# A change to a kernel

A Trainium2 kernel in raw Bass. Each change is traced through the code before it is run; then its result is given, and at the end why.

## The inputs

From the reference program:

~~~python
D_MODEL = 1024
BATCH = 1
SEQ = 512
DEPTH = 1
CHUNK = 64
HEAD_DIM = 64
D_MIX = D_MODEL
LRU_WIDTH = D_MIX // 2
LRU_BLOCKS = LRU_WIDTH // HEAD_DIM
LRU_BLOCK_DIM = LRU_WIDTH // LRU_BLOCKS
CONV_WIDTH = 4
LRU_C = 8.0
SWA_HEADS = D_MIX // 4 // HEAD_DIM
SWA_KV_HEADS = max(SWA_HEADS // 2, 1)
SWA_GROUP = SWA_HEADS // SWA_KV_HEADS
SWA_WIDTH = SWA_HEADS * HEAD_DIM
WINDOW = 128
SWA_NW = WINDOW // CHUNK
SB_HEADS = D_MIX // 4 // HEAD_DIM
SB_WIDTH = SB_HEADS * HEAD_DIM
SB_BLOCK = 128
SPLIT_SIZES = (LRU_WIDTH, LRU_WIDTH, SWA_WIDTH, SWA_KV_HEADS * HEAD_DIM, SWA_KV_HEADS * HEAD_DIM, SB_WIDTH, SB_WIDTH, SB_WIDTH)
PROJ_WIDTH = sum(SPLIT_SIZES)
NUM_BUCKETS = 32
MAX_DISTANCE = 128
N_EXPERTS = 32
TOP_K = 4
D_EXPERT = D_MODEL
SWIGLU_ALPHA = 1.702
SWIGLU_LIMIT = 7.0
MOE_BLOCK = 256
DN_ALPHA = (2 * DEPTH) ** 0.25
DN_BETA = (8 * DEPTH) ** -0.25
LN_EPS = 1e-5
RMS_EPS = 1e-6
kernel_name = 'hybrid_lru_swa_stickbreak_moe_deepnorm'
def setup_inputs(seed: int = 0) -> dict:
    key = jax.random.key(seed)
    k = jax.random.split(key, 32)
    L, D = DEPTH, D_MODEL
    def nrm(i, shape, scale):
        return scale * jax.random.normal(k[i], shape, jnp.float32)
    u = jax.random.uniform(k[31], (L, LRU_WIDTH), jnp.float32, 0.9, 0.999)
    a0 = u ** (1.0 / LRU_C)
    lru_lambda = jnp.log(a0) - jnp.log1p(-a0)
    return {
        'x': nrm(0, (BATCH, SEQ, D), 1.0),
        'ln_in_g': 1.0 + nrm(1, (D,), 0.02),
        'ln_in_b': nrm(2, (D,), 0.02),
        'rel_bias': nrm(3, (NUM_BUCKETS, SWA_HEADS), 0.5),
        'w_in': nrm(4, (L, D, PROJ_WIDTH), D ** -0.5),
        'b_in': nrm(5, (L, PROJ_WIDTH), 0.01),
        'conv_w': nrm(6, (L, CONV_WIDTH, LRU_WIDTH), CONV_WIDTH ** -0.5),
        'conv_b': nrm(7, (L, LRU_WIDTH), 0.01),
        'w_rg_a': nrm(8, (L, LRU_BLOCKS, LRU_BLOCK_DIM, LRU_BLOCK_DIM), LRU_BLOCK_DIM ** -0.5),
        'b_rg_a': nrm(9, (L, LRU_WIDTH), 0.01),
        'w_rg_x': nrm(10, (L, LRU_BLOCKS, LRU_BLOCK_DIM, LRU_BLOCK_DIM), LRU_BLOCK_DIM ** -0.5),
        'b_rg_x': nrm(11, (L, LRU_WIDTH), 0.01),
        'lru_lambda': lru_lambda,
        'sinks': nrm(12, (L, SWA_HEADS), 0.5),
        'grp_gain': 1.0 + nrm(13, (L, D_MIX), 0.02),
        'w_out': nrm(14, (L, D_MIX, D), DN_BETA * D_MIX ** -0.5),
        'b_out': nrm(15, (L, D), 0.01),
        'ln1_g': 1.0 + nrm(16, (L, D), 0.02),
        'ln1_b': nrm(17, (L, D), 0.02),
        'w_router': nrm(18, (L, D, N_EXPERTS), D ** -0.5),
        'b_router': nrm(19, (L, N_EXPERTS), 0.01),
        'w_exp_in': nrm(20, (L, N_EXPERTS, D, 2 * D_EXPERT), D ** -0.5),
        'b_exp_in': nrm(21, (L, N_EXPERTS, 2 * D_EXPERT), 0.01),
        'w_exp_out': nrm(22, (L, N_EXPERTS, D_EXPERT, D), DN_BETA * D_EXPERT ** -0.5),
        'b_exp_out': nrm(23, (L, N_EXPERTS, D), 0.01),
        'ln2_g': 1.0 + nrm(24, (L, D), 0.02),
        'ln2_b': nrm(25, (L, D), 0.02),
    }
def setup_inputs(seed=0):
    import zlib
    import numpy as np
    out = dict(_drawn_inputs(seed))
    spreads = {}
    factors = {'b_rg_a': 24.066,
     'b_rg_x': 8.0,
     'sinks': 7.746,
     'grp_gain': 3.163,
     'b_out': 3.976,
     'b_router': 3.049,
     'b_exp_in': 8.0,
     'b_exp_out': 8.0,
     'ln2_g': 8.094,
     'ln2_b': 7.99}
    for name, (base, spread) in spreads.items():
        noise = np.random.default_rng([zlib.crc32(name.encode()), seed]).standard_normal(out[name].shape)
        drawn = base * np.exp(spread * noise) if base else spread * noise
        out[name] = jnp.asarray(drawn.astype(out[name].dtype))
    for name, factor in factors.items():
        out[name] = (out[name] * factor).astype(out[name].dtype)
    return out
~~~

## The kernel

This version passes the check below. Parts that the changes do not touch are left out, as marked.

~~~python
import math
from contextlib import ExitStack
import concourse.bass as bass
import numpy as np
from concourse import mybir
F32 = mybir.dt.float32
F32R = mybir.dt.float32r
BF16 = mybir.dt.bfloat16
I32 = mybir.dt.int32
ALU = mybir.AluOpType
ACT = mybir.ActivationFunctionType
AX = mybir.AxisListType
P = 128
SEQ = 512
D = 1024
NT = SEQ // P
KD = D // P
LRU_TILES = 4
CHUNK = 64
NCH = SEQ // CHUNK
BKT = 32
NREL = 192
E = 32
TOPK = 4
F = 1024
SLOTS = 128
ALPHA_DN = 2.0 ** 0.25
LN_EPS = 1e-5
RMS_EPS = 1e-6
SW_ALPHA = 1.702
SW_LIMIT = 7.0
NEG = -1e30
MORE_PER_EXPERT = SEQ // SLOTS - 1
def most_over():
    best = 0
    for k in range(1, MORE_PER_EXPERT + 1):
        n = min(E, SEQ * TOPK // (SLOTS * k + 1))
        left = min(SEQ * TOPK - n * (SLOTS * k + 1), SEQ) if n < E else 0
        best = max(best, n * k + max(left - 1, 0) // SLOTS)
    return best
OVER = most_over()
RAW = 6
PARTS = 3
AHEAD = PARTS - 1
CW = 2048
MIX_CHUNKS = 13
IN_CHUNKS = KD
OUT_CHUNKS = KD // 2
EXP_CHUNKS = IN_CHUNKS + OUT_CHUNKS
WIN_ORDER = [6, 7, 8, 4, 5, 0, 1, 2, 3]
C_ID = 0
C_TRI = C_ID + P
C_STRICT = C_TRI + P
C_ONES = C_STRICT + P
C_IOTA = C_ONES + P
C_REL = C_IOTA + P
C_ESEL = C_REL + NREL
C_EIOTA = C_ESEL + E + 1
C_TOK = C_EIOTA + E
C_DUMP = C_TOK + NT
C_PART = C_DUMP + 1
NCONST = C_PART + 1
V_BIN = 0
V_CONVW = 18
V_CONVB = V_CONVW + 16
V_BA = V_CONVB + 4
V_BX = V_BA + 4
V_LAM = V_BX + 4
V_GAIN = V_LAM + 4
V_SINK = V_GAIN + 8
V_LNG = V_SINK + 2
V_LNB = V_LNG + KD
NVEC = V_LNB + KD
KEYS = [512, 384, 256, 128]
KOFF = [0, 512, 896, 1152]
KALL = 1280
def t5_buckets():
    rel = np.arange(NREL) - (P - 1)
    nb = BKT // 2
    exact = nb // 2
    n = np.abs(rel)
    nf = np.maximum(n, 1).astype(np.float32)
    large = exact + (
        np.log(nf / np.float32(exact)) / np.float32(math.log(P / exact)) * np.float32(nb - exact)
    ).astype(np.int32)
    large = np.minimum(large, nb - 1)
    return np.where(rel > 0, nb, 0) + np.where(n < exact, n, large)
def is_first(v):
    return isinstance(v, int) and v == 0
def constant_table():
    c = np.zeros((P, NCONST), np.float32)
    p, f = np.arange(P)[:, None], np.arange(P)[None, :]
    c[:, C_ID:C_ID + P] = p == f
    c[:, C_TRI:C_TRI + P] = p >= f
    c[:, C_STRICT:C_STRICT + P] = p < f
    c[:, C_ONES:C_ONES + P] = 1
    c[:, C_IOTA:C_IOTA + P] = f
    c[:BKT, C_REL:C_REL + NREL] = t5_buckets()[None, :] == np.arange(BKT)[:, None]
    c[:3 * E, C_ESEL:C_ESEL + E] = (np.arange(3 * E) % E)[:, None] == np.arange(E)[None, :]
    c[:, C_EIOTA:C_EIOTA + E] = E - np.arange(E)[None, :]
    c[:, C_TOK:C_TOK + NT] = p + P * np.arange(NT)[None, :]
    c[:, C_DUMP] = SEQ + np.arange(P)
    c[:, C_PART] = np.arange(P)
    return c
JOBS = ["bq0", "bq1", "bk0", "bk1", "bv0", "bv1", "sq0", "sq1", "sk", "sv",
        "x0", "x1", "x2", "x3", "g0", "g1", "g2", "g3"] + [f"r{c}" for c in range(8)]
JOB = {name: n for n, name in enumerate(JOBS)}
STEPS = [("job", "bq0"), ("job", "bq1"), ("job", "bk0"), ("job", "bk1"), ("job", "bv0"), ("job", "bv1"),
         ("z", 0), ("job", "sq0"), ("job", "sq1"), ("s", 0), ("job", "sk"), ("a", 0),
         ("z", 1), ("job", "sv"), ("job", "x0"), ("s", 1), ("job", "x1"), ("a", 1),
         ("z", 2), ("job", "x2"), ("s", 2), ("job", "x3"), ("a", 2),
         ("z", 3), ("job", "g0"), ("s", 3), ("job", "g1"), ("a", 3),
         ("window", 0), ("job", "g2"), ("job", "g3")]
def hybrid_layer(nc, t, out, dbg=None):
    ctx = ExitStack()
    with ctx:
        def sem(name):
            return ctx.enter_context(nc.semaphore(name))
        def sb(name, shape, dt=F32, where=ctx):
            return where.enter_context(nc.sbuf_tensor(name, shape, dt))
        def dram(name, shape, dt=F32):
            return nc.dram_tensor(name, shape, dt, kind="Internal").ap()
        h1_dram = dram("h1_dram", [SEQ, D])
        acc_dram = dram("acc_dram", [SEQ + P, D])
        rel_dram = dram("rel_dram", [4, CHUNK, NREL])
        psum = ctx.enter_context(nc.psum_tensor("banks", [P, 8, 512], F32))
        cst = sb("cst", [P, NCONST])
        vec = sb("vec", [P, NVEC])
        raw = sb("raw", [P, RAW, CW])
        bias_parts = sb("bias_parts", [3 * E, 3 * F], BF16)
        rank = sb("rank", [P, NT, E + 1])
        gate = sb("gate", [P, NT, E + 1])
        count = sb("count", [P, E])
        gain_b = sb("gain_b", [P, D])
        shift_b = sb("shift_b", [P, D])
        ident = cst[:, C_ID:C_ID + P]
        tri = cst[:, C_TRI:C_TRI + P]
        strict = cst[:, C_STRICT:C_STRICT + P]
        ones = cst[:, C_ONES:C_ONES + P]
        mix = ExitStack()
        def mb(name, shape, dt=F32):
            return sb(name, shape, dt, mix)
        x = mb("x", [P, NT, D])
        hT = mb("hT", [P, KD, SEQ])
        y = mb("y", [P, KD, SEQ])
        conv_in = mb("conv_in", [P, LRU_TILES, SEQ + 3])
        xc = mb("xc", [P, LRU_TILES, SEQ])
        sbq = mb("sbq", [P, 4, SEQ])
        sbk = mb("sbk", [P, 2, SEQ])
        vpad = mb("vpad", [P, NT, 4, P])
        qbd = mb("qbd", [P, 2, NCH, P])
        kdup = mb("kdup", [P, 2, CHUNK + SEQ])
        vdup = mb("vdup", [P, NT, 2, P])
        vshift = mb("vshift", [P, NT, 2, P])
        zl = mb("zl", [P, 2, KALL])
        z, lg = zl[:, 0, :], zl[:, 1, :]
        wrg = mb("wrg", [P, LRU_TILES, 2, P])
        bout_b = mb("bout_b", [P, D])
        vrow = mb("vrow", [1, 384])
        relb = mb("relb", [BKT, 4])
        rel_sb = mb("rel_sb", [4, NREL])
        band = mb("band", [P, 2, P])
        band0 = mb("band0", [P, 2, P])
        tmp = mb("tmp", [P, SEQ])
        stats = mb("stats", [P, NT, 2, 6])
        mv = mb("mv", [P, NT, 2])
        rstd = mb("rstd", [P, NT])
        q8 = mb("q8", [P, 4])
        half_b = mb("half_b", [P, 8])
        sp_a = mb("sp_a", [P, 4])
        sp_b = mb("sp_b", [P, 4])
        sp_c = mb("sp_c", [P, 4])
        sp_d = mb("sp_d", [P, 4])
        pos_hs = mb("pos_hs", [P, 4])
        neg_hs = mb("neg_hs", [P, 4])
        mx = mb("mx", [P, 16])
        nmx = mb("nmx", [P, 16])
        psums = mb("psums", [P, 16])
        esink = mb("esink", [P, 16])
        w_rt = mb("w_rt", [P, KD, E])
        b_rt = mb("b_rt", [1, E])
        left = mb("left", [P, NT, E])
        hot = mb("hot", [P, NT, E])
        cand = mb("cand", [P, NT, E])
        pick = mb("pick", [P, TOPK, NT, E])
        top = mb("top", [P, NT, TOPK])
        best = mb("best", [P, NT])
        gsum = mb("gsum", [P, NT])
        prob = vpad[:, :, :, :].rearrange("p a b c -> p (a b) c")
        probT = sbq[:, :, :].rearrange("p a (b c) -> p (a b) c", c=P)
        t_a, t_x = hT[:, 0:4, :], hT[:, 4:8, :]
        rinv = qbd[:, :, :, :].rearrange("p a b c -> p (a b c)")[:, 0:3 * SEQ].rearrange("p (g s) -> p g s", g=3)
        squares = [conv_in[:, c, 0:SEQ] for c in range(4)]
        squares += [vshift[:, 2 * c:2 * c + 2, :, :].rearrange("p a b c -> p (a b c)") for c in range(2)]
        squares += [sbk[:, c, :] for c in range(2)]
        scaled = hT[:, :, :].rearrange("p k s -> p (k s)").rearrange("p (i d) -> p i d", i=NT)
        scaled_pad = xc[:, 0:2, :].rearrange("p a b -> p (a b)")
        h1T = y
        bsrc = zl[0:3 * E, :, :].rearrange("p a b -> p (a b)")[:, 0:3 * F // 2]
        x_in = [sem(f"x_in{i}") for i in range(NT)]
        cst_in = sem("cst_in")
        param_in = sem("param_in")
        rel_in = sem("rel_in")
        rel_ready, rel_copied, rel_out = sem("rel_ready"), sem("rel_copied"), sem("rel_out")
        band_in = sem("band_in")
        band_ready = sem("band_ready")
        zeroed = sem("zeroed")
        var_ready, std_ready, xn_ready = sem("var_ready"), sem("std_ready"), sem("xn_ready")
        hT_ready, hT_copied = sem("hT_ready"), sem("hT_copied")
        res_ready = sem("res_ready")
        raw_in = [sem(f"raw_in{s}") for s in range(RAW)]
        small_ready = sem("small_ready")
        sp_exp, sp_e = sem("sp_exp"), sem("sp_e")
        job_ready, job_copied = sem("job_ready"), sem("job_copied")
        z_ready, z_logs = sem("z_ready"), sem("z_logs")
        sp_ready = sem("sp_ready")
        sums_ready, sums_used = sem("sums_ready"), sem("sums_used")
        w_exp, w_ready = sem("w_exp"), sem("w_ready")
        av_ready, av_copied = sem("av_ready"), sem("av_copied")
        kdup_ready, vshift_ready = sem("kdup_ready"), sem("vshift_ready")
        conv_ready = sem("conv_ready")
        win_ready, win_max, win_exp, win_prob = sem("win_ready"), sem("win_max"), sem("win_exp"), sem("win_prob")
        pT_ready, pT_copied = sem("pT_ready"), sem("pT_copied")
        wo_ready, wo_copied = sem("wo_ready"), sem("wo_copied")
        lru_exp, lru_om, lru_sqrt, lru_out = sem("lru_exp"), sem("lru_om"), sem("lru_sqrt"), sem("lru_out")
        y_sq, ss_ready, ms_ready, rms_ready, yn_ready = (
            sem("y_sq"), sem("ss_ready"), sem("ms_ready"), sem("rms_ready"), sem("yn_ready"))
        out_ready, out_added = sem("out_ready"), sem("out_added")
        var1_ready, std1_ready, h1_ready = sem("var1_ready"), sem("std1_ready"), sem("h1_ready")
        ln1_in = sem("ln1_in")
        bsrc_in, bparts_ready, bsrc_free = sem("bsrc_in"), sem("bparts_ready"), sem("bsrc_free")
        dbg_out = sem("dbg_out")
        h1_out = sem("h1_out")
        acc_scaled, acc_out = sem("acc_scaled"), sem("acc_out")
        h1T_ready, h1T_copied = sem("h1T_ready"), sem("h1T_copied")
        rt_in, rt_ready = sem("rt_in"), sem("rt_ready")
        top_ready, top_exp, hot_ready, rank_sums = sem("top_ready"), sem("top_exp"), sem("hot_ready"), sem("rank_sums")
        lo_done = sem("lo_done")
        def wide(v):
            return bass.AP(tensor=v.tensor, offset=v.offset, ap=[[0, P], [1, D]])
        w_in, w_out = t["w_in"], t["w_out"]
        def mixer_chunk(g):
            if g < 9:
                src, c = w_in, WIN_ORDER[g]
            else:
                src, c = w_out, g - 9
            return src[:, 256 * c:256 * c + 256].rearrange("(k p) n -> p k n", p=P)
        def stream(turn, c0):
            return c0 + EXP_CHUNKS * turn
        def raw_full(turn, c0):
            return 16 * ((MIX_CHUNKS + c0) // RAW + 1) + 16 * (EXP_CHUNKS // RAW) * turn
        def mixer_raw(g):
            return raw[:, g % RAW, :].rearrange("p (k n) -> p k n", k=KD)
        with mix, nc.Block() as block:
# ... lines 255 to 282 left out
            def _(act):
# ... lines 284 to 423 left out
                for h in range(2):
                    if h:
                        act.wait_ge(bsrc_free, 1)
                    for m in range(3):
                        lo, hi = (0, 1536) if h == 0 else (1536, 3072)
                        for name, a, b in (("b_exp_in", 0, 2 * F), ("b_exp_out", 2 * F, 3 * F)):
                            u, v = max(lo, a), min(hi, b)
                            if u < v:
                                act.dma_start(bsrc[E * m:E * m + E, u - lo:v - lo], t[name][:, u - a:v - a])\
# ... lines 433 to 699 left out
            def _(pe):
# ... lines 701 to 743 left out
                def logits(h):
                    pe.wait_ge(job_copied, JOB["bk1"] + 1)
                    if h:
                        pe.wait_ge(sums_used, h)
                    else:
                        pe.wait_ge(rel_copied, 1)
                    for b in range(NT):
                        o = psum[:, 4 + min(b, 2), (256 if b == 3 else 0):(256 if b == 3 else 0) + KEYS[b]]
                        last = pe.matmul(o, sbk[:, h // 2, P * b:P * b + P], sbq[:, h, P * b:SEQ], start=True, stop=True)
                    last.then_inc(z_ready, 1)
                def suffix_sums(h):
                    pe.wait_ge(sp_ready, h + 1)
                    for j in range(NT):
                        base = 256 if j == 3 else 0
                        for b in range(j, NT):
                            o = psum[:, 4 + min(j, 2), base + P * (b - j):base + P * (b - j) + KEYS[b]]
                            last = pe.matmul(o, tri if b == j else ones, lg[:, KOFF[b]:KOFF[b] + KEYS[b]],
                                             start=(b == j), stop=(b == NT - 1))
                    last.then_inc(sums_ready, 1)
                def values(h):
                    pe.wait_ge(w_ready, h + 1)
                    pe.wait_ge(job_copied, JOB["bv1"] + 1)
                    if h == 2:
                        pe.wait_ge(av_copied, 1)
                    for b in range(NT):
                        last = pe.matmul(psum[:, 7, P * b:SEQ], vpad[:, b, h, :], z[:, KOFF[b]:KOFF[b] + KEYS[b]],
                                         start=(h % 2 == 0 and b == 0), stop=(h % 2 == 1 and b == NT - 1))
                    if h % 2:
                        last.then_inc(av_ready, 1)
# ... lines 773 to 852 left out
        def eb(name, shape, dt=F32):
            return sb(name, shape, dt, ex)
        hi = eb("hi", [P, PARTS, CW], F32R)
        lo = eb("lo", [P, PARTS, CW], F32R)
        xg = eb("xg", [P, D])
        x_hi = eb("x_hi", [P, KD, SLOTS], F32R)
# ... lines 859 to 893 left out
        MAIN = EXP_CHUNKS * E
        def begins(e):
            return IN_CHUNKS + EXP_CHUNKS * (e - 1)
        with ex, nc.Block() as block:
            @block.sync
            def _(sp):
                def load(src, turn, c0):
                    s = (MIX_CHUNKS + c0) % RAW
                    dst = raw[:, s, :]
                    if len(src.shape) == 3:
                        dst = dst.rearrange("p (k n) -> p k n", k=2)
                    sp.wait_ge(lo_done, stream(turn, c0) - (RAW - 1))
                    sp.dma_start(dst, src).then_inc(raw_in[s], 16)
                def first_matrix(e, c):
                    return t["w_exp_in"][e, P * c:P * c + P, :]
                def second_matrix(e, c):
                    return t["w_exp_out"][e, 2 * P * c:2 * P * c + 2 * P, :].rearrange("(k p) n -> p k n", p=P)
                def rows(w, e, r0, n):
                    return w[bass.ds(e, 1), r0:r0 + n, :].rearrange("a r n -> (a r) n")
                for q in range(RAW, IN_CHUNKS):
                    load(first_matrix(0, q), 0, q)
                with sp.Fori(1, E) as i:
                    for c in range(EXP_CHUNKS):
                        if c < IN_CHUNKS:
                            load(rows(t["w_exp_in"], i, P * c, P), i - 1, begins(1) + c)
                        else:
                            k = c - IN_CHUNKS
                            src = rows(t["w_exp_out"], i - 1, 2 * P * k, 2 * P).rearrange("(k p) n -> p k n", p=P)
                            load(src, i - 1, begins(1) + c)
                for c in range(OUT_CHUNKS):
                    load(second_matrix(E - 1, c), 0, begins(E) + c)
                sp.wait_ge(scattered, 16 * E)
# ... lines 926 to 940 left out
            def _(act):
                def part(turn, c0):
                    g = MIX_CHUNKS + c0
                    act.wait_ge(raw_in[g % RAW], raw_full(turn, c0))
                    if c0 >= PARTS:
                        act.wait_ge(chunk_used, stream(turn, c0) - (PARTS - 1))
                    act.activation(hi[:, c0 % PARTS, :], raw[:, g % RAW, :], ACT.Copy).then_inc(hi_done, 1)
                def x_part(v):
                    act.wait_ge(xT_ready, v + 1)
                    act.activation(x_hi[:, :, :], psum[:, 6:8, :].rearrange("p a (b s) -> p (a b) s", s=SLOTS),
                                   ACT.Copy).then_inc(x_hi_done, 1)
                def a_part(v):
                    act.wait_ge(aT_ready, v + 1)
                    act.activation(a_hi[:, :, :], psum[:, 6:8, :].rearrange("p a (b s) -> p (a b) s", s=SLOTS),
                                   ACT.Copy).then_inc(a_hi_done, 1)
                def sigmoid(v):
                    act.wait_ge(glu_ready, v + 1)
                    act.activation(sig[:, :], glu[:, :], ACT.Sigmoid, scale=SW_ALPHA).then_inc(sig_ready, 1)
                def scale_y(v, col):
                    act.wait_ge(y_ready, v + 1)
                    act.wait_ge(scattered, 16 * v)
                    act.activation(ye[:, :].rearrange("p (a n) -> p a n", a=2), psum[:, 4:6, :], ACT.Copy,
                                   scale=slot_gate[:, col:col + 1]).then_inc(y_scaled, 1)
                x_part(0)
                for q in range(IN_CHUNKS + AHEAD):
                    if q == IN_CHUNKS:
                        sigmoid(0)
# ... lines 968 to 970 left out
                with act.Fori(1, E) as i:
                    for c in range(AHEAD, IN_CHUNKS + AHEAD):
                        part(i - 1, begins(1) + c)
                    sigmoid(i)
                    x_part(i + 1)
                    for c in range(IN_CHUNKS + AHEAD, EXP_CHUNKS + AHEAD):
                        part(i - 1, begins(1) + c)
                    scale_y(i - 1, 2)
                    a_part(i)
                for c in range(AHEAD, OUT_CHUNKS):
                    part(0, begins(E) + c)
                scale_y(E - 1, 1)
# ... lines 983 to 997 left out
                def held():
                    pool.sem_inc(pool_steps, 1)
# ... lines 1000 to 1014 left out
                def gather(v):
                    pool.wait_ge(slots_ready, v + 1)
                    if not is_first(v):
                        pool.wait_ge(xT_ready, v)
                        held()
                    pool.indirect_dma_start(xg[:, :], None, h1_dram,
                                            bass.IndirectOffsetOnAxis(ap=src_row[:, 0:1], axis=0)).then_inc(gathered, 16)
                def bias_rows(dst, e, signal):
                    held()
                    col = cst[0:3 * E, bass.ds(C_ESEL + e, 1)]
                    pool.tensor_copy(dst[:, :], col.broadcast_to([3 * E, SLOTS])).then_inc(signal, 1)
                def scatter(v, col):
                    pool.wait_ge(y_scaled, v + 1)
                    pool.wait_ge(scattered, 16 * v)
                    held()
                    pool.indirect_dma_start(acc_dram, bass.IndirectOffsetOnAxis(ap=dst_row[:, col:col + 1], axis=0),
                                            ye[:, :], None, compute_op=ALU.add).then_inc(scattered, 16)
# ... lines 1032 to 1067 left out
            def _(dve):
                def part(turn, c0):
                    g = MIX_CHUNKS + c0
                    dve.wait_ge(hi_done, stream(turn, c0) + 1)
                    if c0 >= PARTS:
                        dve.wait_ge(chunk_used, stream(turn, c0) - (PARTS - 1))
                    dve.tensor_tensor(lo[:, c0 % PARTS, :], raw[:, g % RAW, :], hi[:, c0 % PARTS, :].bitcast(F32),
                                      ALU.subtract).then_inc(lo_done, 1)
                def slots(v):
# ... lines 1077 to 1097 left out
                def x_part(v):
                    dve.wait_ge(x_hi_done, v + 1)
                    dve.tensor_tensor(x_lo[:, :, :], psum[:, 6:8, :].rearrange("p a (b s) -> p (a b) s", s=SLOTS),
                                      x_hi[:, :, :].bitcast(F32), ALU.subtract).then_inc(x_lo_done, 1)
                def a_part(v):
                    dve.wait_ge(a_hi_done, v + 1)
                    dve.tensor_tensor(a_lo[:, :, :], psum[:, 6:8, :].rearrange("p a (b s) -> p (a b) s", s=SLOTS),
                                      a_hi[:, :, :].bitcast(F32), ALU.subtract).then_inc(a_lo_done, 1)
                def swiglu(v):
                    dve.wait_ge(hidden_ready, v + 1)
                    dve.tensor_scalar(glu[:, :].rearrange("p (a n) -> p a n", a=2), psum[:, 0:2, :], SW_LIMIT, None,
                                      ALU.min).then_inc(glu_ready, 1)
                    dve.tensor_scalar(lin[:, :].rearrange("p (a n) -> p a n", a=2), psum[:, 2:4, :], SW_LIMIT, -SW_LIMIT,
                                      ALU.min, ALU.max)
                    dve.drain()
                    dve.scalar_tensor_tensor(lin[:, :], lin[:, :], 1.0, glu[:, :], ALU.add, ALU.mult)
                    dve.drain()
                    dve.wait_ge(sig_ready, v + 1)
                    dve.tensor_tensor(lin[:, :], lin[:, :], sig[:, :], ALU.mult).then_inc(act_ready, 1)
# ... lines 1117 to 1162 left out
                x_part(0)
                for q in range(IN_CHUNKS + AHEAD):
                    if q == 4:
                        slots(1)
# ... lines 1167 to 1171 left out
                with dve.Fori(1, E) as i:
                    for c in range(AHEAD, IN_CHUNKS + AHEAD):
                        if c == 5:
                            slots(i + 1)
                        part(i - 1, begins(1) + c)
                    swiglu(i)
                    x_part(i + 1)
                    for c in range(IN_CHUNKS + AHEAD, EXP_CHUNKS + AHEAD):
                        part(i - 1, begins(1) + c)
                    a_part(i)
                for c in range(AHEAD, OUT_CHUNKS):
                    part(0, begins(E) + c)
                dve.wait_ge(over_ready, 1)
# ... lines 1185 to 1198 left out
            def _(pe):
                def pick(v):
                    pe.wait_ge(sel_ready, v + 1)
                    if not is_first(v):
                        pe.wait_ge(slots_ready, v)
                    for i in range(NT):
                        last = pe.matmul(psum[:, 4, 0:3], sel[:, i, :], tok[:, i, :], start=(i == 0), stop=(i == NT - 1))
                    last.then_inc(slots_picked, 1)
                def turn_x(v):
                    pe.wait_ge(gathered, 16 * (v + 1))
                    for k in range(KD):
                        last = pe.transpose(psum[:, 6 + k // 4, P * (k % 4):P * (k % 4) + P], xg[:, P * k:P * k + P], ident)
                    last.then_inc(xT_ready, 1)
                def turn_act(v):
                    pe.wait_ge(act_ready, v + 1)
                    for k in range(KD):
                        last = pe.transpose(psum[:, 6 + k // 4, P * (k % 4):P * (k % 4) + P], lin[:, P * k:P * k + P], ident)
                    last.then_inc(aT_ready, 1)
                def products(turn, c0, bank, banks, steps, s_hi, s_lo, k0, first):
                    pe.wait_ge(hi_done, stream(turn, c0) + 1)
                    pe.wait_ge(lo_done, stream(turn, c0) + 1)
                    w_hi, w_lo = hi[:, c0 % PARTS, :], lo[:, c0 % PARTS, :]
                    for m in range(steps):
                        k = k0 + m
                        for s, w, new in ((s_hi, w_hi, True), (s_hi, w_lo, False), (s_lo, w_hi, False)):
                            for n in range(banks):
                                at = 512 * (banks * m + n)
                                last = pe.matmul(psum[:, bank + n, :], s[:, k, :], w[:, at:at + 512],
                                                 start=(first and m == 0 and new), stop=False)
                    last.then_inc(chunk_used, 1)
# ... lines 1229 to 1244 left out
                def second_product(v, turn, c0):
                    pe.wait_ge(a_hi_done, v + 1)
                    pe.wait_ge(a_lo_done, v + 1)
                    if not is_first(v):
                        pe.wait_ge(y_scaled, v)
                    for c in range(OUT_CHUNKS):
                        products(turn, c0 + c, 4, 2, 2, a_hi, a_lo, 2 * c, c == 0)
                    pe.wait_ge(bias_out_ready, v + 1)
                    for n in range(2):
                        last = pe.matmul(psum[:, 4 + n, :], bias_out[:, :],
                                         bias_parts[:, 2 * F + 512 * n:2 * F + 512 * n + 512], start=False, stop=True)
                    last.then_inc(y_ready, 1)
# ... lines 1257 to 1297 left out
            def _(sp):
                for i in range(NT):
                    sp.dma_start(s[:, i, :], acc_dram[P * i:P * i + P, :]).then_inc(sum_in[i], 16)
                for i in range(NT):
                    sp.wait_ge(shifted, i + 1)
                    sp.dma_start(out[P * i:P * i + P, :], s[:, i, :]).then_inc(out_done, 16)
                sp.wait_ge(out_done, 16 * NT)
            @block.scalar
            def _(act):
                act.dma_start(gain2[:, :], wide(t["ln2_g"])).then_inc(ln2_in, 16)
                act.dma_start(shift2[:, :], wide(t["ln2_b"])).then_inc(ln2_in, 16)
                act.wait_ge(var2_ready, 1)
                act.activation(rstd2[:, :], rstd2[:, :], ACT.Sqrt).then_inc(std2_ready, 1)
# ... lines 1311 to 1331 left out
def kernel(**inputs):
    from concourse import bacc
    from concourse.bass_utils import run_bass_kernel_spmd
    nc = bacc.Bacc("TRN2", target_bir_lowering=False, num_devices=1)
    arrays = {f"in_{k}": np.ascontiguousarray(v) for k, v in laid_out(inputs).items()}
    t = {k[3:]: nc.dram_tensor(k, v.shape, F32, kind="ExternalInput").ap() for k, v in arrays.items()}
    out = nc.dram_tensor("out_0", [SEQ, D], F32, kind="ExternalOutput").ap()
    hybrid_layer(nc, t, out)
    r = run_bass_kernel_spmd(nc, [arrays], core_ids=[0])
    return r.results[0]["out_0"].reshape(1, SEQ, D)
def laid_out(inputs):
    a = {k: np.asarray(v) for k, v in inputs.items()}
    def cols(v):
        return np.asarray(v, np.float32).reshape(-1, P).T
# ... lines 1346 to 1369 left out
~~~

## The check

Each version is built for the chip and then run in the instruction-level simulator with its race detector on. The run must end, and the outputs must be finite and agree with the reference within bounds. A version can fail by a data race, a semaphore race, a deadlock, NaN or inf, wrong values, a read of memory that it has not written, or a refusal by the build. The simulator fills memory that was never written with NaN and refuses most reads of bytes that still belong to an earlier tile.

## Change 1, to the kernel above

~~~diff
--- before.py
+++ after.py
@@ -40,13 +40,13 @@
     return best
 OVER = most_over()
 RAW = 6
-PARTS = 3
-AHEAD = PARTS - 1
+PARTS = 6
 CW = 2048
 MIX_CHUNKS = 13
 IN_CHUNKS = KD
 OUT_CHUNKS = KD // 2
 EXP_CHUNKS = IN_CHUNKS + OUT_CHUNKS
+AHEAD = min(PARTS - 1, OUT_CHUNKS)
 WIN_ORDER = [6, 7, 8, 4, 5, 0, 1, 2, 3]
 C_ID = 0
 C_TRI = C_ID + P
~~~

### Trace

1. The diff, in order.
 - `PARTS` goes from 3 to 6. It touches `hi` and `lo`, both `[P, PARTS, CW]`, the slot index `c0 % PARTS`, and the `chunk_used` waits.
 - `AHEAD = PARTS - 1` (2) is removed.
 - `AHEAD = min(PARTS - 1, OUT_CHUNKS)` = min(5, 4) = 4 is added after `OUT_CHUNKS`. It touches the `part` loop bounds on ACT and DVE, and their order against `sigmoid`, `x_part`, `scale_y` and `a_part`.

2. Names. `AHEAD` now follows `KD`-based `IN_CHUNKS` and `OUT_CHUNKS`. No printed line between the old and the new place reads it.

3. Space. `hi` plus `lo` is 2 × 6 × 2048 × 4 = 98304 bytes.
 - The outer tensors are raw 49152, cst 903 × 4 = 3612, vec 304, bias_parts 6144, rank and gate 1056, count 128, and gain_b and shift_b 8192. The sum is 68588.
 - `xg`, two x parts, two a parts, `glu`, `lin`, `sig` and `ye` at 4096 each give 36864, taking the unprinted shapes from their use.
 - With `sel` at about 2048 the total is near 205804, against about 208 KiB. About 7 KiB remains for unprinted small tensors. The full total cannot be formed, but no overflow is shown.

4. Slots. `EXP_CHUNKS` = 12 and 12 % 6 = 0, so slot `c0 % 6` agrees with the stream index on every turn.
 - Chunk 0 uses slot 0, chunk 6 reuses slot 0, and the wait is `chunk_used >= 6 - 5 = 1`, so chunk 0 has been used.
 - Mid stream, turn 10 with c0 = 12 is stream 132, slot 0, and the wait is 127: chunk 126, the former owner, is finished.
 - The last chunk, c0 = 383 with turn 0, goes to slot 5 and waits for 378, which means chunk 377 (377 % 6 = 5).
 - Both `part` functions carry this wait, so old readers are finished before `hi` or `lo` is overwritten.

5. Coverage. The prologue covers 0..11. Trip i = 1 covers `c` 4..11 and 12..15, thus 12..19 and 20..23. Trip i = 31 has base 8 + 360 = 368, thus 372..379 and 380..383. The tail `range(4, 4)` is empty, and 384 chunks = 12 × 32 have been made. Hence `min` with `OUT_CHUNKS` prevents parts past the end.

6. Does running further ahead starve the raw loads? `load` waits `lo_done >= stream - 5`, so chunk q needs chunk q-6 split. `part` q waits `raw_full`, unchanged with RAW = 6. The last load 383 waits for 378. The extra parts add no dependency on a later load.

7. Deadlock around `sigmoid(i)`. In trip i ACT now splits `c` 4..11 before it. At `c` = 11 the wait needs chunk `c` = 5, an input chunk of expert i, used. Of the parts, PE needs only earlier ones for that. Then `hidden_ready` needs `c` 0..7, all split. After `x_part(i + 1)`, `c` = 15 needs `c` = 9, a second-matrix chunk of expert i-1, already split. No cycle appears in the printed waits.

8. DVE `slots(i + 1)` sits at `c == 5`; `range(4, 12)` still contains 5, and the prologue still contains q = 4. Before it DVE has made input chunks 0..4, as before. It closes for DVE.

9. Banks 6 and 7: can `turn_act(i)` overwrite what `x_part(i + 1)` reads?
 - `turn_act` waits only `act_ready`, which `swiglu(i)` sets before DVE's `x_part(i + 1)`.
 - Formerly second-matrix chunks `c` = 10, 11 were split after `x_part`, so `second_product(i - 1)` placed before `turn_act(i)` would order it. With AHEAD = 4 those chunks are split earlier and that implicit order disappears.
 - In the prologue no second product exists, so an implicit order there could not have come from it. The PE main order and its extra waits are left out. This stays open, the largest risk.

10. Bank 4: `pick(i + 1)` writes `psum[:, 4, 0:3]` after `scale_y(i - 2)` read it. `scale_y` on ACT formerly preceded part `c` = 2 and now precedes part `c` = 4. `pick` waits `sel_ready` and `slots_ready`. Whether `sel_ready` follows `y_scaled`, through Pool's `scatter`, is left out, as is where `first_product` calls it. `second_product` itself has `pe.wait_ge(y_scaled, v)`, which closes its own write against the read of `scale_y(v - 1)`.

11. `turn_x(i + 1)` against `a_part(i - 1)`: `gather` waits `slots_ready`, and DVE sets that in trip i after its `a_part(i - 1)`, which waited `a_hi_done`. Both readers are finished; this order survives AHEAD = 4.

12. Weighing. Arithmetic does not change, slots are guarded by `act.wait_ge(chunk_used, stream(turn, c0) - (PARTS - 1))`, and the ends match. The riskiest access is the PSUM reuse of steps 9 and 10; a data race would be the first fault if PE carries no wait of its own. The prologue argues that PE has explicit ordering, and no printed line completes a failure. The forecast is a narrow pass.

Verdict before the run: it passes the check (chance of passing: 53 in 100).

### Result

The version passed the check.

## Why change 1 passed

A near version deadlocked:

~~~text
DeadlockException: Deadlock detected!
simulate(): machine quiescent with 5 timeline(s) still parked — deadlock:
  Core 0: ACT waits for SP, SP waits for PL, PL waits for ACT.
  The program has branches, so an instruction said to be still to come may never run.
  Core 0: ACT is stuck at I-1884 (RegisterAlu, just before kernel.py:947): raw_in1 (Sem120) is 1056 and must be >= 1072. SP I-1665 (DMACopy, kernel.py:906) would add 16, but comes 13 instructions after I-1626, where SP is stuck; 1 more instruction would add to it.
[cut]
~~~

From that version to this one:

~~~diff
--- before.py
+++ after.py
@@ -42,5 +42,4 @@
 RAW = 6
 PARTS = 6
-AHEAD = PARTS - 1
 CW = 2048
 MIX_CHUNKS = 13
@@ -48,4 +47,5 @@
 OUT_CHUNKS = KD // 2
 EXP_CHUNKS = IN_CHUNKS + OUT_CHUNKS
+AHEAD = min(PARTS - 1, OUT_CHUNKS)
 WIN_ORDER = [6, 7, 8, 4, 5, 0, 1, 2, 3]
 C_ID = 0
~~~

The place most likely to break is the last trip of `act.Fori(1, E)` and `dve.Fori(1, E)`, where `part` runs ahead of the loads. The main pass's loads stop at chunk 383: `load(second_matrix(E - 1, c), 0, begins(E) + c)` ends at 380 + 3, and `MAIN = EXP_CHUNKS * E` = 384. The last trip's base is 8 + 12 × 30 = 368, and its top `c` is `EXP_CHUNKS + AHEAD - 1`. With `AHEAD = min(PARTS - 1, OUT_CHUNKS)` = 4 that is `c` = 15, chunk 383. The tail `range(AHEAD, OUT_CHUNKS)` is then empty and all 384 chunks are split.

The near version had `AHEAD` = 5, so `c` = 16 and chunk 384. Its slot is (13 + 384) % 6 = 1, and `raw_full(30, 24)` = 16 × 7 + 16 × 2 × 30 = 1072. The message shows `raw_in1` at 1056 and needing 1072; 1056 is chunk 378's value. No main-pass load serves chunk 384.

ACT therefore stops before `scale_y(30, 2)`, Pool's `scatter(30)` lacks `y_scaled`, and SP likely sits at `sp.wait_ge(scattered, 16 * E)`, with the next load to slot 1 behind it. That is the printed ring ACT, SP, PL.

The rule comes from the code: the run-ahead may not exceed `OUT_CHUNKS`, the second-matrix chunks of expert `E - 1` that are loaded after the last trip's own `EXP_CHUNKS` chunks.

On a chip. No chip run of this version is shown, and a pass in the simulator leaves that open.

The trace in hindsight. The forecast was right, and step 5 decided it: it counts the parts to 383 and states that `min` prevents parts past the end. The near run confirms that bound.

One detail is false. Step 4 says "c0 = 383 with turn 0"; the tail is empty, so the last chunk runs as turn 30, c0 = 23. Stream 383, slot 5 and wait 378 stay the same.

Steps 9 and 10 left doubts over banks 6, 7 and 4 that rest on left-out PE and Pool lines; step 9's inference from the prologue is a guess. Step 11 rests partly on the left-out `slots`, and step 3's total on unprinted shapes. The pass shows the build found space and the race detector reported nothing there in this run; which wait orders those banks is not shown.

To carry over. When a change deepens the run-ahead of a software-pipelined loop, count the last trip's highest chunk index against the number of chunks loaded, and check that the empty or shortened tail still gives the exact total. A consumer one chunk past the end waits for a load that may itself sit behind that consumer's later work.
